# A change to a kernel

A Trainium2 kernel in raw Bass. Each change is traced through the code before it is run; then its result is given, and at the end why.

## The inputs

From the reference program:

~~~python
D_MODEL = 1024
BATCH = 1
SEQ = 128
DEPTH = 2
DEC_BATCH = 1
DEC_SEQ = 256
PAST_LEN = 128
GRID_W = 64
N_HEADS = 8
N_KV_HEADS = 2
HEAD_DIM = 64
GQA_GROUP = N_HEADS // N_KV_HEADS
AXIS_ROPE_DIM = HEAD_DIM // 2
ROPE_THETA = 10000.0
Q_BLOCK = 128
ATT_Q = N_HEADS * HEAD_DIM
ATT_KV = N_KV_HEADS * HEAD_DIM
CONV_CH = 512
CONV_K = 31
FOURIER_GROUPS = 4
FOURIER_GROUP_CH = 128
FOURIER_CH = FOURIER_GROUPS * FOURIER_GROUP_CH
SGU_GROUPS = 4
SGU_GROUP_CH = 128
SGU_CH = SGU_GROUPS * SGU_GROUP_CH
CHUNK = 128
FFN_DIM = 2816
N_SUBLAYERS = 3
N_MOD = 3 * N_SUBLAYERS
EVEN_IN = ATT_Q + 2 * ATT_KV + 2 * CONV_CH
EVEN_OUT = ATT_Q + CONV_CH
ODD_IN = FOURIER_CH + 2 * SGU_CH
ODD_OUT = FOURIER_CH + SGU_CH
N_EVEN = (DEPTH + 1) // 2
N_ODD = DEPTH // 2
RMS_EPS = 1e-6
LN_EPS = 1e-5
kernel_name = 'hybrid_diffusion_prefix_trunk_step'
_drawn_inputs = setup_inputs
def setup_inputs(seed: int = 0) -> dict:
    key = jax.random.key(seed)
    ks = jax.random.split(key, 25)
    def nrm(k, shape, s):
        return jax.random.normal(k, shape, jnp.float32) * s
    return {
        'x_prompt': nrm(ks[0], (BATCH, SEQ, D_MODEL), 1.0),
        'x_sample': nrm(ks[1], (DEC_BATCH, DEC_SEQ, D_MODEL), 1.0),
        'cache_k': nrm(ks[2], (DEC_BATCH, N_EVEN, PAST_LEN, N_KV_HEADS, HEAD_DIM), 1.0),
        'cache_v': nrm(ks[3], (DEC_BATCH, N_EVEN, PAST_LEN, N_KV_HEADS, HEAD_DIM), 1.0),
        'c': nrm(ks[4], (DEC_BATCH, D_MODEL), 1.0),
        'c_ctx': nrm(ks[5], (D_MODEL,), 1.0),
        'w_mod': nrm(ks[6], (DEPTH, D_MODEL, N_MOD * D_MODEL), 0.3 * D_MODEL ** -0.5),
        'b_mod': nrm(ks[7], (DEPTH, N_MOD * D_MODEL), 0.01),
        'norm_g': 1.0 + nrm(ks[8], (DEPTH, N_SUBLAYERS, D_MODEL), 0.05),
        'ffn_w_in': nrm(ks[9], (DEPTH, 2, D_MODEL, 2 * FFN_DIM), D_MODEL ** -0.5),
        'ffn_w_out': nrm(ks[10], (DEPTH, 2, FFN_DIM, D_MODEL), FFN_DIM ** -0.5),
        'ev_w_in': nrm(ks[11], (N_EVEN, D_MODEL, EVEN_IN), D_MODEL ** -0.5),
        'ev_w_out': nrm(ks[12], (N_EVEN, EVEN_OUT, D_MODEL), EVEN_OUT ** -0.5),
        'q_norm_g': 1.0 + nrm(ks[13], (N_EVEN, HEAD_DIM), 0.05),
        'k_norm_g': 1.0 + nrm(ks[14], (N_EVEN, HEAD_DIM), 0.05),
        'conv_w': nrm(ks[15], (N_EVEN, CONV_K, CONV_CH), CONV_K ** -0.5),
        'conv_b': nrm(ks[16], (N_EVEN, CONV_CH), 0.01),
        'conv_norm_g': 1.0 + nrm(ks[17], (N_EVEN, CONV_CH), 0.05),
        'conv_norm_b': nrm(ks[18], (N_EVEN, CONV_CH), 0.01),
        'od_w_in': nrm(ks[19], (N_ODD, D_MODEL, ODD_IN), D_MODEL ** -0.5),
        'od_w_out': nrm(ks[20], (N_ODD, ODD_OUT, D_MODEL), ODD_OUT ** -0.5),
        'sgu_norm_g': 1.0 + nrm(ks[21], (N_ODD, SGU_CH), 0.05),
        'sgu_norm_b': nrm(ks[22], (N_ODD, SGU_CH), 0.01),
        'sgu_w': nrm(ks[23], (N_ODD, SGU_GROUPS, CHUNK, CHUNK), CHUNK ** -0.5),
        'sgu_b': 1.0 + nrm(ks[24], (N_ODD, SGU_GROUPS, CHUNK), 0.01),
    }
def setup_inputs(seed=0):
    import zlib
    import numpy as np
    out = dict(_drawn_inputs(seed))
    spreads = {}
    factors = {'cache_k': 8.0,
     'cache_v': 8.0,
     'b_mod': 3.836,
     'q_norm_g': 8.0,
     'conv_b': 8.0,
     'conv_norm_g': 8.0,
     'conv_norm_b': 8.0,
     'sgu_norm_g': 8.0,
     'sgu_norm_b': 8.0,
     'sgu_b': 8.0}
    for name, (base, spread) in spreads.items():
        noise = np.random.default_rng([zlib.crc32(name.encode()), seed]).standard_normal(out[name].shape)
        drawn = base * np.exp(spread * noise) if base else spread * noise
        out[name] = __import__('jax').numpy.asarray(drawn.astype(out[name].dtype))
    for name, factor in factors.items():
        out[name] = (out[name] * factor).astype(out[name].dtype)
    return out
~~~

## The kernel

This version passes the check below. Parts that the changes do not touch are left out, as marked.

~~~python
from contextlib import ExitStack
import numpy as np
import concourse.bass as bass
import concourse.mybir as mybir
FP32 = mybir.dt.float32
F32R = mybir.dt.float32r
ALU = mybir.AluOpType
ACT = mybir.ActivationFunctionType
AX = mybir.AxisListType
P = 128
D_MODEL, CTX, LAT, PAST = 1024, 128, 256, 128
TOK = CTX + LAT
TT = TOK // P
SEGS = [(0, 0, CTX), (1, CTX, TOK)]
KT = D_MODEL // P
FFN = 2816
FT = FFN // P
HEADS, KV_HEADS, HD = 8, 2, 64
# ... lines 19 to 30 left out
RMS_EPS, LN_EPS = 1e-6, 1e-5
# ... lines 32 to 40 left out
FFN_OUT_UNITS = FT // 2
FFN_UNITS = FT + FFN_OUT_UNITS
# ... lines 43 to 63 left out
B_BMOD, B_CONV_B = 0, MODT
B_CN_G, B_CN_B, B_SN_G, B_SN_B = (B_CONV_B + CT * i for i in range(1, 5))
# ... lines 66 to 69 left out
def shape_constants():
    ident = np.eye(P, dtype=np.float32)
    swap = ident.reshape(P // 2, 2, P)[:, ::-1].reshape(P, P)
# ... lines 73 to 87 left out
    return (ident, np.ascontiguousarray(rope, dtype=np.float32), np.ascontiguousarray(fourier, dtype=np.float32))
# ... lines 89 to 115 left out
def modulation_pairs(w_mod):
    w = w_mod[0, :, 0:2 * D_MODEL].reshape(KT, P, 2, KT, P).transpose(3, 1, 0, 2, 4)
# ... lines 118 to 120 left out
def modulation_rows(w_mod):
    w = w_mod.transpose(0, 2, 1).reshape(2 * MODT, P, D_MODEL)[FIRST_TILES:]
    return np.ascontiguousarray(w, dtype=np.float32)
def build(nc, cache_k, cache_v, c, c_ctx, sgu_w, sgu_b, k_ident, k_rope, k_fourier, w_units, w_pairs, w_rows,
          x_cols, cond_cols, cols_a, cols_b, conv_cols, y_cols, new_cache_k, new_cache_v):
    ctx = ExitStack()
    with ctx:
        def sb(name, shape, dt=FP32, stack=ctx):
            return stack.enter_context(nc.sbuf_tensor(name, shape, dt))
        def sem(name):
            return ctx.enter_context(nc.semaphore(name))
# ... lines 132 to 135 left out
        w_hi = sb("w_hi", [P, RING, UNIT], F32R)
        m_raw = sb("m_raw", [P, MRING, UNIT])
        x = sb("x", [P, KT, TOK])
        a_hi = sb("a_hi", [P, KT, TOK], F32R)
        a_lo = sb("a_lo", [P, KT, TOK], F32R)
# ... lines 141 to 146 stand in the diff
        cond = sb("cond", [P, KT, COND_ROWS])
        cond_raw = sb("cond_raw", [P, 2 * KT])
        mod_pick = sb("mod_pick", [P, 2])
        mod_part = sb("mod_part", [P, 2, PAIR])
        scale_bias = sb("scale_bias", [P, KT])
# ... lines 152 to 155 left out
        stat = sb("stat", [P, 32])
        stat_row = sb("stat_row", [P, 32])
        warm = sb("warm", [P, 16])
        glu = sb("glu", [P, 1, TOK])
        r = ExitStack()
        h_hi = sb("h_hi", [P, FT, TOK], F32R, r)
        h_lo = sb("h_lo", [P, FT, TOK], F32R, r)
# ... lines 163 to 169 stand in the diff
        r.close()
        r = ExitStack()
        e_diag = sb("e_diag", [P, TT, P], stack=r)
        taps_buf = sb("taps_buf", [P, TAP_BUFS, CONV_N], stack=r)
        padded = sb("padded", [P, CT, PAD_N], stack=r)
# ... lines 175 to 207 left out
        ps = ctx.enter_context(nc.psum_tensor("ps", [P, 8, 512], FP32))
        raw_in = [sem(f"raw_in{i}") for i in range(RING)]
        hi_done = sem("hi_done")
        lo_done = sem("lo_done")
        unit_done = sem("unit_done")
        pair_in = [sem(f"pair_in{k}") for k in range(KT)]
        mod_used = sem("mod_used")
        tile_in = [sem(f"tile_in{i}") for i in range(TRING)]
        half_used, tile_used = sem("half_used"), sem("tile_used")
        rows_in, silu_rows = sem("rows_in"), sem("silu_rows")
        part_copied = sem("part_copied")
        cols_done = sem("cols_done")
        first_mods = sem("first_mods")
        first_sums = sem("first_sums")
        const_in, cond_in = sem("const_in"), sem("cond_in")
        x_in = [sem(f"x_in{h}") for h in range(2)]
        vectors_in = sem("vectors_in")
        setup = sem("setup")
        pick_ready = sem("pick_ready")
# ... lines 227 to 234 stand in the diff
        silu_done, h_hi_done = sem("silu_done"), sem("h_hi_done")
        prod_done, h_ready = sem("prod_done"), sem("h_ready")
        out_done = sem("out_done")
        e_in, e_zero, sig_done, glu_done, conv_done = (
            sem(n) for n in ("e_in", "e_zero", "sig_done", "glu_done", "conv_done"))
        qk_copied, qk_sq_done, qk_stat, qk_ms, qk_root, qk_wide_done, qk_bc, qk_normed = (
            sem(n) for n in ("qk_copied", "qk_sq_done", "qk_stat", "qk_ms", "qk_root", "qk_wide_done",
                             "qk_bc", "qk_normed"))
        swap_done, roped, e_t, e_tc, kdup_done, cache_out = (
            sem(n) for n in ("swap_done", "roped", "e_t", "e_tc", "kdup_done", "cache_out"))
        score_done, max_done, exp_done, prob_done, pt_done, pt_copied, pv_done = (
            sem(n) for n in ("score_done", "max_done", "exp_done", "prob_done", "pt_done", "pt_copied", "pv_done"))
        mix_hi, mix_ready = sem("mix_hi"), sem("mix_ready")
        tap_ready, tap_added = sem("tap_ready"), sem("tap_added")
        ln_mean_done, ln_xc, ln_sq, ln_stat, ln_ms, ln_root, ln_diag, ln_bc, ln_y = (
            sem(n) for n in ("ln_mean_done", "ln_xc", "ln_sq", "ln_stat", "ln_ms", "ln_root",
                             "ln_diag", "ln_bc", "ln_y"))
        ln_out = sem("ln_out")
        conv_summed, v_summed = sem("conv_summed"), sem("v_summed")
        ln_added = sem("ln_added")
        o_in, o_copied, o_t, o_tc, o_z_done, o_z_copied, o_sgu, o_bias, o_four = (
            sem(n) for n in ("o_in", "o_copied", "o_t", "o_tc", "o_z_done", "o_z_copied", "o_sgu", "o_bias",
# ... lines 257 to 264 left out
        def mod_rows(b):
            return m_raw[:, b // 2, b % 2 * D_MODEL:(b % 2 + 1) * D_MODEL]
        def cond_row(cnd):
            return mod_rows(TRING + cnd)
# ... lines 269 to 273 left out
        def _(sp):
            def load_unit(u, i=0):
                sp.wait_ge(unit_done, u + 1 + RING * i)
                sp.dma_start(w_raw[:, slot(u), :].unsqueeze(1),
# ... lines 278 to 280 left out
            def load_tile(n, i=0):
                sp.wait_ge(tile_used, n + 1 + sum(STEP_TILES) * i)
                sp.dma_start(mod_rows(n % TRING).unsqueeze(1),
                             w_rows[bass.ds(n + sum(STEP_TILES) * i, 1)].rearrange("t p n -> p t n")
                             ).then_inc(tile_in[n % TRING], 16)
            def load_ffn(s):
                u0, n = UNIT0[s], TILE0[s]
                if s == 0:
                    load_unit(u0)
                    load_pair(0)
                    load_pair(1)
                    load_unit(u0 + 1)
                    for k in range(2, KT):
                        load_pair(k)
                    load_unit(u0 + 2)
# ... lines 296 to 298 left out
                    for cnd, src in enumerate((c_ctx.unsqueeze(0), c)):
                        sp.dma_start(cond_row(cnd), src.to_broadcast([P, D_MODEL])).then_inc(rows_in, 16)
                else:
                    load_unit(u0)
                    load_unit(u0 + 1)
                    load_unit(u0 + 2)
# ... lines 305 to 308 left out
                for rounds, with_tiles in ((TILE_LOOPS[s], True), (LOOPS - TILE_LOOPS[s], False)):
                    if rounds:
                        with sp.Fori(0, rounds) as i:
                            for b in range(RING):
                                load_unit(u0 + 3 + RING * done + b, i)
# ... lines 314 to 318 left out
                for j, tiles in enumerate(TILES_OUT[s]):
                    load_unit(u0 + FT + 1 + j)
# ... lines 321 to 324 left out
            sp.dma_start(ident[:], k_ident).then_inc(const_in, 16)
# ... lines 326 to 343 left out
            for j in range(M1_UNITS):
                load_unit(u + j)
                if j == 3:
# ... lines 347 to 350 left out
                    for g in range(CT):
                        sp.dma_start(bs[:, g, :], sgu_b[0, g:g + 1, :].to_broadcast([P, P])).then_inc(o_in, 16)
            load_ffn(5)
            for d in range(KT):
                sp.wait_ge(x_ready, KT * N_SUB + d + 1)
                sp.dma_start(y_cols[:, d, :], x[:, d, :]).then_inc(out_done, 16)
            sp.wait_ge(out_done, 16 * KT)
            sp.wait_ge(cache_out, 32)
        @block.gpsimd
        def _(pool):
# ... lines 361 to 366 stand in the diff
                    if n > 1 or d > 1:
                        pool.wait_ge(acc_done, (ADDED - 1) * (n - 1) + d - 1)
                    first = n_sq[:, 0, :] if d == 1 else n_acc[:]
                    nc.gpsimd.tensor_tensor(n_acc[:], first, n_sq[:, d, :], ALU.add).then_inc(acc_done, 1)
# ... lines 371 to 379 left out
            for m, j in enumerate(POOL_TILES):
                acc = conv[:, j, :]
                for k in range(1, CONV_K):
# ... lines 383 to 386 left out
                    nc.gpsimd.tensor_tensor(acc, acc, taps_buf[:, n % TAP_BUFS, :], ALU.add).then_inc(tap_added, 1)
            pool.wait_ge(tap_added, len(POOL_TILES) * (CONV_K - 1))
            def add_channel_squares(m, sq):
                for j in range(1, CT):
# ... lines 391 to 393 left out
                    nc.gpsimd.tensor_tensor(sq[:, 0, :], sq[:, 0, :], sq[:, j, :], ALU.add).then_inc(ln_added, 1)
# ... lines 395 to 398 left out
            pool.wait_ge(acc_done, (ADDED - 1) * 4)
            for j in range(1, CT):
# ... lines 401 to 403 left out
                nc.gpsimd.tensor_tensor(o_vn[:, 0, 0:TOK], o_v[:, 0, :] if j == 1 else o_vn[:, 0, 0:TOK], o_v[:, j, :],
                                        ALU.add).then_inc(v_summed, 1)
            pool.wait_ge(v_summed, CT - 1)
            add_channel_squares(1, o_sq)
            pool.wait_ge(ln_added, 2 * (CT - 1))
# ... lines 409 to 415 stand in the diff
                nc.scalar.activation(cond[:, :, i:i + 1], cond_raw[:, i * KT:(i + 1) * KT].unsqueeze(2),
                                     ACT.Silu).then_inc(cond_ready, 1)
            def split(u, i=0):
                act.wait_ge(raw_in[slot(u)], 16 * (u // RING + 1) + 16 * i)
                act.wait_ge(unit_done, u + 1 + RING * i)
                nc.scalar.activation(w_hi[:, slot(u), :], w_raw[:, slot(u), :], ACT.Copy).then_inc(hi_done, 1)
            def preload(n, func):
                nc.scalar.activation(warm[:, n:n + 1], ones[:, 0:1], func)
# ... lines 424 to 433 stand in the diff
                        act.wait_ge(full_done, 2 * (KT * n + d) + cnd + 1)
                        nc.scalar.activation(a_hi[:, d, lo:hi], n_full[:, d, lo:hi], ACT.Identity,
                                             bias=m_shift[:, n, d, cnd:cnd + 1]).then_inc(a_hi_done, 1)
            def ffn(s):
                u0, f = UNIT0[s], FFN_AT[s]
                def step(t, b, i):
                    if u0 + t:
                        split(u0 + t + 2, i)
                    act.wait_ge(unit_done, RING + u0 + t + 1 + RING * i)
# ... lines 443 to 452 left out
                split(u0 + FT + 2)
                ahead = min(FFN_UNITS - FT - 2, UNITS - (u0 + FT + 3))
                with act.Fori(0, ahead // RING) as i:
                    for b in range(RING):
                        split(u0 + FT + 3 + b, i)
                for b in range(ahead // RING * RING, ahead):
                    split(u0 + FT + 3 + b)
                if s < 5:
                    split(u0 + FFN_UNITS + 1)
            norm_stats(0)
# ... lines 463 to 468 left out
            for cnd in range(2):
                nc.scalar.activation(cond_row(cnd), cond_row(cnd), ACT.Silu).then_inc(silu_rows, 1)
            ffn(0)
            norm_stats(1)
# ... lines 473 to 479 left out
            def tap_products(m, k0, k1):
                j = POOL_TILES[m]
                for k in range(k0, k1):
                    w = conv_wt[:, j, k:k + 1]
                    src = padded[:, j, k:k + CONV_N]
                    if k == 0:
                        act.wait_ge(glu_done, j + 1)
                        nc.scalar.activation(conv[:, j, :], src, ACT.Identity, scale=w,
                                             bias=vec_b[:, B_CONV_B + j:B_CONV_B + j + 1]).then_inc(tap_ready, 1)
# ... lines 489 to 492 left out
                    nc.scalar.activation(taps_buf[:, n % TAP_BUFS, :], src, ACT.Copy, scale=w).then_inc(tap_ready, 1)
# ... lines 494 to 498 left out
            for n in range(2, 5):
# ... lines 500 to 502 left out
                for h in range(2):
# ... lines 504 to 507 left out
                    if tile is not None:
                        act.wait_ge(qk_copied, m + 1)
                        nc.scalar.activation(qk_sq[:, tile, :], dst, ACT.Square).then_inc(qk_sq_done, 1)
# ... lines 511 to 518 left out
            nc.scalar.activation(stat_row[:, 0:30], stat[:, 0:30], ACT.Sqrt).then_inc(qk_root, 1)
# ... lines 520 to 534 left out
            for m in range(PAIR_STEPS + 1):
                if m < PAIR_STEPS:
# ... lines 537 to 542 left out
                    for h in range(2):
                        n = 2 * m + h
                        ins = nc.scalar.activation(probs(m)[:, h, 0:width], ps[:, SCORE_BANK[m % 2] + h, 0:width], ACT.Exp,
                                                   bias=smaxn[:, n:n + 1], scale=HD ** -0.5, accum_out=ssum[:, n:n + 1])
# ... lines 547 to 567 left out
            def layer_norm_root(m, src):
                for j in range(CT):
                    act.wait_ge(ln_xc, CT * m + j + 1)
                    nc.scalar.activation(qk_sq[:, j, :] if m == 0 else o_sq[:, j, :], src[:, j, :],
                                         ACT.Square).then_inc(ln_sq, 1)
                act.wait_ge(ln_ms, m + 1)
                nc.scalar.activation(stat_row[:, 0:TT], stat[:, 0:TT], ACT.Sqrt).then_inc(ln_root, 1)
# ... lines 575 to 577 left out
            for j in range(CT):
                act.wait_ge(ln_y, j + 1)
                nc.scalar.activation(qk[:, j, :], qk_sq[:, j, :], ACT.Silu, bias=vec_b[:, B_CN_B + j:B_CN_B + j + 1],
                                     scale=vec_b[:, B_CN_G + j:B_CN_G + j + 1]).then_inc(ln_out, 1)
# ... lines 582 to 595 left out
            for j in range(6):
# ... lines 597 to 602 left out
                if j == 2:
                    for k in range(CT):
                        act.wait_ge(ln_xc, CT + k + 1)
                        nc.scalar.activation(o_sq[:, k, :], o_v[:, k, :], ACT.Square).then_inc(ln_sq, 1)
                if j == 4:
                    act.wait_ge(ln_ms, 2)
                    nc.scalar.activation(stat_row[:, 0:TT], stat[:, 0:TT], ACT.Sqrt).then_inc(ln_root, 1)
            for j in range(CT):
                act.wait_ge(ln_y, CT + j + 1)
                nc.scalar.activation(o_v[:, j, :], o_sq[:, j, :], ACT.Identity, bias=vec_b[:, B_SN_B + j:B_SN_B + j + 1],
                                     scale=vec_b[:, B_SN_G + j:B_SN_G + j + 1]).then_inc(ln_out, 1)
# ... lines 614 to 619 left out
            for tt in range(TT):
                act.wait_ge(o_t, tt + 2)
                nc.scalar.activation(o_vn[:, tt, :], ps[:, O_VBANK[tt], :], ACT.Copy).then_inc(o_tc, 1)
            split(u + 8)
            for g in range(CT):
                act.wait_ge(o_four, g + 1)
                for _, lo, hi in SEGS:
                    nc.scalar.activation(a_hi[:, g, lo:hi], ps[:, 4 + g, lo:hi], ACT.Copy,
                                         scale=float((hi - lo) * P) ** -0.5).then_inc(mix_hi, 1)
# ... lines 629 to 634 left out
            norm_stats(5)
# ... lines 636 to 638 left out
        def _(dve):
            self_n = [0]
            def mark(ins):
                ins.then_inc(dve_self, 1)
                self_n[0] += 1
                return self_n[0]
            def split(u, i=0):
                dve.wait_ge(hi_done, u + 1 + RING * i)
                nc.vector.tensor_tensor(w_lo[:, slot(u), :], w_raw[:, slot(u), :], w_hi[:, slot(u), :].bitcast(FP32),
                                        ALU.subtract).then_inc(lo_done, 1)
# ... lines 649 to 653 left out
            def first_modulation(k):
                dve.wait_ge(cols_done, k + 1)
                nc.vector.tensor_scalar(m_shift[:, 0, k, :], ps[:, 7, 0:2], vec_a[:, A_BMOD + k:A_BMOD + k + 1], None, ALU.add)
                nc.vector.tensor_scalar(m_scale[:, 0, k, :], ps[:, 7, 2:4], scale_bias[:, k:k + 1],
                                        vec_a[:, A_NORM_G + k:A_NORM_G + k + 1], ALU.add, ALU.mult).then_inc(first_mods, 1)
            def mod_tile(n, i=0):
# ... lines 660 to 663 left out
                for cnd, out, done in ((0, row_products(), half_used), (1, mod_rows(n % TRING), tile_used)):
                    nc.vector.scalar_tensor_tensor(
                        out, mod_rows(n % TRING), 1.0, cond_row(cnd), ALU.mult, ALU.mult,
                        accum_out=mod_cols[:, bass.ds(FIRST_TILES + n + step * i, 1), cnd]).then_inc(done, 1)
            def mod_ready(tiles):
                dve.wait_ge(tile_used, TRING + tiles - FIRST_TILES)
            def bias(s, which):
                layer, m = s // 3, 3 * (s % 3) + which
                v, base = (vec_a, A_BMOD) if layer == 0 else (vec_b, B_BMOD)
                return v[:, base + m * KT:base + (m + 1) * KT].unsqueeze(2).to_broadcast([P, KT, 2])
# ... lines 674 to 676 left out
            def modulation_in(s):
                mod_ready((3 * s + 2) * KT)
                mark(nc.vector.tensor_tensor(m_shift[:, s], raw_mod(s, 0), bias(s, 0), ALU.add))
                dve.wait_ge(dve_self, mark(nc.vector.tensor_tensor(m_scale[:, s], raw_mod(s, 1), bias(s, 1), ALU.add)))
                g = vec_a[:, A_NORM_G + s * KT:A_NORM_G + (s + 1) * KT].unsqueeze(2).to_broadcast([P, KT, 2])
                dve.wait_ge(dve_self, mark(nc.vector.scalar_tensor_tensor(
                    m_scale[:, s], m_scale[:, s], 1.0, g, ALU.add, ALU.mult)))
            def modulation_gate(s):
                mod_ready(3 * (s + 1) * KT)
                n = mark(nc.vector.tensor_tensor(m_gate[:, s], raw_mod(s, 2), bias(s, 2), ALU.add))
                dve.wait_ge(dve_self, n)
                if s % 3 != 1:
                    dve.wait_ge(dve_self, mark(nc.vector.tensor_scalar(m_gate[:, s], m_gate[:, s], 0.5, None, ALU.mult)))
            def residual(s, d):
# ... lines 691 to 707 stand in the diff
            def low(n, d):
                for cnd, lo, hi in SEGS:
                    dve.wait_ge(a_hi_done, 2 * (KT * n + d) + cnd + 1)
                    ins = nc.vector.scalar_tensor_tensor(a_lo[:, d, lo:hi], n_full[:, d, lo:hi],
                                                         m_shift[:, n, d, cnd:cnd + 1],
# ... lines 713 to 723 stand in the diff
                def step(t, b, i, tiles):
                    if u0 + t:
                        split(u0 + t + 2, i)
                    dve.wait_ge(silu_done, FT * f + t + 1 + RING * i)
                    nc.vector.tensor_tensor(glu[:, 0, :], glu[:, 0, :], ps[:, 2 * b + 1, 0:TOK],
                                            ALU.mult).then_inc(prod_done, 1)
# ... lines 730 to 748 left out
                n += sum(STEP_TILES) * TILE_LOOPS[s]
                for j, tiles in enumerate(TILES_OUT[s]):
                    if u0 + FT + 2 + j < UNITS:
                        split(u0 + FT + 2 + j)
                    for _ in range(tiles):
# ... lines 754 to 763 stand in the diff
                    else:
                        dve.wait_ge(unit_done, RING + u0 + FFN_UNITS)
                    residual(s, d)
            dve.sem_inc(lo_done, RING)
            dve.sem_inc(tile_used, TRING)
# ... lines 769 to 771 left out
            nc.vector.tensor_reduce(mod_pick[:], ident[:].rearrange("p (a b) -> p b a", a=4)[:, 0:2, :], axis=AX.X,
                                    op=ALU.add).then_inc(pick_ready, 1)
            for h in range(2):
                dve.wait_ge(x_in[h], 16)
                dve.sem_inc(x_ready, KT // 2)
            dve.wait_ge(vectors_in, 16)
            dve.wait_ge(dve_self, mark(nc.vector.tensor_scalar(
                scale_bias[:], vec_a[:, A_BMOD + KT:A_BMOD + 2 * KT], 1.0, None, ALU.add)))
            for d in range(1, KT):
                dve.wait_ge(sq_done, d + 1)
                if d > 1:
# ... lines 783 to 794 stand in the diff
            first_modulation(1)
            dve.wait_ge(first_mods, 2)
            scaled(0, 1)
            low(0, 1)
            part_copy(2)
            split(1)
            first_modulation(2)
            for k in range(2, KT):
                dve.wait_ge(first_mods, k + 1)
                scaled(0, k)
                if k + 1 < KT:
                    part_copy(k + 1)
                low(0, k)
                if k + 1 < KT:
                    first_modulation(k + 1)
# ... lines 810 to 816 stand in the diff
            def taps(j, k0, k1):
                for k in range(k0, k1):
                    if k == 0:
                        ins = nc.vector.tensor_scalar(conv[:, j, :], padded[:, j, 0:CONV_N], conv_wt[:, j, 0:1],
                                                      vec_b[:, B_CONV_B + j:B_CONV_B + j + 1], ALU.mult, ALU.add)
                    else:
                        dve.wait_ge(dve_self, tap_at[j])
                        ins = nc.vector.scalar_tensor_tensor(conv[:, j, :], padded[:, j, k:k + CONV_N],
                                                             conv_wt[:, j, k:k + 1], conv[:, j, :], ALU.mult, ALU.add)
                    if k < CONV_K - 1:
                        tap_at[j] = mark(ins)
                    else:
                        ins.then_inc(conv_done, 1)
            def glu_mul(j):
                dve.wait_ge(sig_done, j + 1)
                dve.wait_ge(e_zero, 1)
                for sgm, lo, hi in SEGS:
                    ins = nc.vector.tensor_tensor(padded[:, j, PAD_AT[sgm]:PAD_AT[sgm] + hi - lo],
                                                  e_sig[:, j % 2, lo:hi], ps[:, GLU_BANK[j], lo:hi], ALU.mult)
# ... lines 836 to 850 left out
            nc.vector.tensor_scalar(stat[:, 0:NS], ps[:, 6, 0:NS], 1.0 / HD, RMS_EPS, ALU.mult, ALU.add).then_inc(qk_ms, 1)
            dve.wait_ge(qk_root, 1)
            dve.wait_ge(dve_self, mark(nc.vector.reciprocal(stat_row[:, 0:NS], stat_row[:, 0:NS])))
            nc.vector.tensor_copy(qk_wide[:], stat_row[:, 0:NS].unsqueeze(2).to_broadcast([P, NS, HD])).then_inc(qk_wide_done, 1)
# ... lines 855 to 857 left out
            for j in range(QT + 1):
                dve.wait_ge(qk_bc, j + 1)
                col = B_QG if j < QT else B_KG
                nc.vector.scalar_tensor_tensor(qk[:, j, :], qk[:, j, :], vec_b[:, col:col + 1], ps[:, BC_BANKS[j], 0:TOK],
                                               ALU.mult, ALU.mult).then_inc(qk_normed, 1)
            dve.wait_ge(e_in, 48)
            dve.wait_ge(qk_normed, QT + 1)
            a = mark(nc.vector.tensor_tensor(rot[:], qk[:, :, CTX:], rope[:, R_COS:R_COS + LAT].unsqueeze(1)
                                             .to_broadcast([P, QT + 1, LAT]), ALU.mult))
            dve.wait_ge(dve_self, a)
            dve.wait_ge(swap_done, 1)
            for lo, hi, bank in SWAP_BANKS:
                n = hi - lo
                a = mark(nc.vector.tensor_tensor(qk[:, lo:hi, CTX:], ps[:, bank, 0:n * LAT].rearrange("p (c b) -> p c b", c=n),
                                                 rope[:, R_SIN:R_SIN + LAT].unsqueeze(1).to_broadcast([P, n, LAT]), ALU.mult))
            dve.wait_ge(dve_self, a)
            nc.vector.tensor_tensor(qk[:, :, CTX:], qk[:, :, CTX:], rot[:], ALU.add).then_inc(roped, 1)
# ... lines 875 to 878 left out
            def attention(m):
                width = CTX if m % TT == 0 else LAT + PAST
# ... lines 881 to 883 left out
                a = mark(nc.vector.tensor_reduce(smax[:, at], ps[:, bank:bank + 2, 0:width], axis=AX.X, op=ALU.max))
                dve.wait_ge(dve_self, a)
                nc.vector.tensor_scalar(smaxn[:, at], smax[:, at], -(HD ** -0.5), None, ALU.mult).then_inc(max_done, 1)
            def normalize(m):
                width = CTX if m % TT == 0 else LAT + PAST
                dve.wait_ge(exp_done, m + 1)
                dve.wait_ge(dve_self, mark(nc.vector.reciprocal(srec[:, 2 * m:2 * m + 2], ssum[:, 2 * m:2 * m + 2])))
                for h in range(2):
                    buf = probs(m)[:, h, 0:width]
                    ins = nc.vector.tensor_scalar(buf, buf, srec[:, 2 * m + h:2 * m + h + 1], None, ALU.mult)
# ... lines 894 to 915 left out
            dve.wait_ge(dve_self, mark(nc.vector.tensor_tensor(conv_sum(), conv[:, 0, :], conv[:, 1, :], ALU.add)))
            dve.wait_ge(dve_self, mark(nc.vector.tensor_tensor(conv_sum(), conv_sum(), conv[:, 2, :], ALU.add)))
            dve.wait_ge(tap_added, len(POOL_TILES) * (CONV_K - 1))
            nc.vector.tensor_tensor(conv_sum(), conv_sum(), conv[:, 3, :], ALU.add).then_inc(conv_summed, 1)
            def layer_norm(m, src, dst, sq, at):
                dve.wait_ge(ln_mean_done, m + 1)
                for j in range(CT):
                    for sgm, lo, hi in SEGS:
                        ins = nc.vector.tensor_tensor(dst[:, j, lo:hi], src[:, j, at[sgm]:at[sgm] + hi - lo],
                                                      ps[:, 4, lo:hi], ALU.subtract)
                    ins.then_inc(ln_xc, 1)
            def layer_norm_scale(m, bank, diag):
                dve.wait_ge(ln_stat, m + 1)
                nc.vector.tensor_scalar(stat[:, 0:TT], ps[:, bank, 0:TT], 1.0 / CONV_CH, LN_EPS, ALU.mult, ALU.add).then_inc(ln_ms, 1)
                dve.wait_ge(ln_root, m + 1)
                dve.wait_ge(dve_self, mark(nc.vector.reciprocal(stat[:, 8:8 + TT], stat_row[:, 0:TT])))
                for tt in range(TT):
                    ins = nc.vector.tensor_scalar(diag[:, tt, :], ident[:], stat[:, 8 + tt:9 + tt], None, ALU.mult)
# ... lines 934 to 941 left out
            for j in range(CT):
                nc.vector.tensor_tensor(qk_sq[:, j, :].rearrange("p (a b) -> p a b", a=TT),
                                        qk[:, j, :].rearrange("p (a b) -> p a b", a=TT),
                                        ps[:, 4:4 + TT, TOK:], ALU.mult).then_inc(ln_y, 1)
# ... lines 946 to 949 left out
            modulation_in(2)
            for d in range(KT):
                if d % 4 < 3:
                    dve.wait_ge(y_done, (KT - 1) + (d // 4) * 3 + d % 4 + 1)
# ... lines 954 to 966 stand in the diff
            split(u + 3)
            split(u + 4)
            layer_norm(1, o_v, o_v, o_sq, [0, CTX])
            split(u + 5)
# ... lines 971 to 974 left out
            for j in range(CT):
                nc.vector.tensor_tensor(o_sq[:, j, :], o_v[:, j, :], ps[:, 4, 0:TOK], ALU.mult).then_inc(ln_y, 1)
            split(u + 8)
            for g in range(CT):
                dve.wait_ge(mix_hi, 2 * QT + 2 * g + 2)
                for _, lo, hi in SEGS:
                    ins = nc.vector.scalar_tensor_tensor(a_lo[:, g, lo:hi], ps[:, 4 + g, lo:hi], float((hi - lo) * P) ** -0.5,
                                                         a_hi[:, g, lo:hi].bitcast(FP32), ALU.mult, ALU.subtract)
# ... lines 983 to 985 left out
            for g in range(CT):
                dve.wait_ge(o_sgu, g + 1)
                a = mark(nc.vector.tensor_tensor(o_sq[:, g, :].rearrange("p (a b) -> p a b", a=TT),
                                                 ps[:, g, 0:TOK].rearrange("p (a b) -> p a b", a=TT),
                                                 bs[:, g:g + 1, :].to_broadcast([P, TT, P]), ALU.add))
                dve.wait_ge(dve_self, a)
                dve.wait_ge(o_copied, 12)
                nc.vector.tensor_tensor(o_sq[:, g, :], o_sq[:, g, :], o_u[:, g, :], ALU.mult).then_inc(o_bias, 1)
# ... lines 994 to 1001 left out
            modulation_in(5)
            for d in range(KT):
                if d % 4 < 3:
                    dve.wait_ge(y_done, 3 * (KT - 1) + 6 + (d // 4) * 3 + d % 4 + 1)
# ... lines 1006 to 1012 stand in the diff
        def _(pe):
            mm = nc.tensor.matmul
            def three(out, whi, wlo, mhi, mlo, start, stop):
                mm(out, whi, mhi, start=start, stop=False)
                mm(out, whi, mlo, start=False, stop=False)
                return mm(out, wlo, mhi, start=False, stop=stop)
# ... lines 1019 to 1049 left out
            def mod_sums(k):
# ... lines 1051 to 1053 left out
                for t in range(KT):
                    j = t % 4
                    ins = mm(ps[32 * j:32 * j + 32, SUM_BANK[k % 2], 0:PAIR], cond[:, t, :],
                             first_pair(k)[:, t * PAIR:(t + 1) * PAIR], start=t < 4, stop=t >= 4)
                ins.then_inc(mod_used, 1)
            def mod_columns(k):
# ... lines 1060 to 1062 left out
                for q in range(PAIR_TILES):
                    ins = mm(ps[:, 7, 2 * q:2 * q + 2], mod_part[:, k % 2, q * P:(q + 1) * P], mod_pick[:], start=True, stop=True)
                ins.then_inc(cols_done, 1)
            def token_sums(out, src, k, last):
                for tt in range(TT):
                    ins = mm(out[:, tt:tt + 1], src[:, tt * P:(tt + 1) * P], ones[:, 0:1], start=(k == 0 and tt == 0),
                             stop=last, skip_group_check=True)
                return ins
            def spread(bank, diag):
                for tt in range(TT):
# ... lines 1073 to 1087 stand in the diff
            def norm(n):
                norm_sums(n)
                keep_busy(BUSY_SUMS)
                norm_spread(n)
                keep_busy(BUSY_SPREAD)
            def ffn(s):
                u0, f = UNIT0[s], FFN_AT[s]
                def step(t, i):
                    pe.wait_ge(prod_done, FT * f + t + 1 + RING * i)
                    in_unit(u0 + t, 2 * (t % RING), i)
                if s:
                    first_units(u0, (0, 2), s)
# ... lines 1100 to 1114 left out
                out_unit(u0 + FT, 0, 0, True)
                pe.wait_ge(h_ready, 1 + FT * (f + 1))
                rounds = (FFN_OUT_UNITS - 2) // RING
                with pe.Fori(0, rounds) as i:
                    for b in range(RING):
                        out_unit(u0 + FT + 1 + b, 1 + b, i)
                for t in range(1 + RING * rounds, FFN_OUT_UNITS - 1):
                    out_unit(u0 + FT + t, t, 0)
                u = u0 + FFN_UNITS - 1
# ... lines 1124 to 1130 left out
            def proj_out(u, kt0, d0, last, ready, beside=None):
# ... lines 1132 to 1138 left out
                                    a_hi[:, kt0 + k, :], a_lo[:, kt0 + k, :], not last and k == 0, last and k == 3)
                    if last:
                        ins.then_inc(y_done if d < 3 else unit_done, 1)
                    if d == 2 and beside is not None:
                        beside()
# ... lines 1144 to 1150 stand in the diff
            token_sums(ps[:, 0, :], n_acc[:], 0, True).then_inc(stat_done, 1)
            keep_busy(BUSY_SUMS)
            norm_spread(0)
            pe.wait_ge(cond_ready, 2)
            mod_sums(0)
# ... lines 1156 to 1183 left out
            def qk_sums(j):
                pe.wait_ge(qk_sq_done, (j + 1) % (QT + 1) + 1)
                for tt in range(TT):
                    n = 2 * (TT * j + tt)
                    ins = mm(ps[:, 6, n:n + 2], qk_sq[:, j, tt * P:(tt + 1) * P], pick_half[:], start=True, stop=True)
# ... lines 1189 to 1197 left out
            nc.tensor.transpose(ps[:, 2, 0:P], ck_nat[:], ident[:])
            for tt in range(TT):
                ins = nc.tensor.transpose(ps[:, 3, tt * P:(tt + 1) * P], v_raw[:, tt * P:(tt + 1) * P], ident[:])
# ... lines 1201 to 1207 left out
            for j in range(QT + 1):
                for tt in range(TT):
                    n = 2 * (TT * j + tt)
                    ins = mm(ps[:, BC_BANKS[j], tt * P:(tt + 1) * P], qk_wide[:, n:n + 2, :].rearrange("p a b -> p (a b)"),
                             ident[:], start=True, stop=True)
                ins.then_inc(qk_bc, 1)
            pe.wait_ge(qk_normed, 3)
            for lo, hi, bank in SWAP_BANKS:
                for j in range(lo, hi):
                    pe.wait_ge(qk_normed, j + 1)
                    ins = mm(ps[:, bank, (j - lo) * LAT:(j - lo + 1) * LAT], rope[:, R_SWAP:R_SWAP + P], qk[:, j, CTX:],
                             start=True, stop=True)
            ins.then_inc(swap_done, 1)
            nc.tensor.transpose(ps[:, 3, 0:P], qk[:, QT, 0:CTX], ident[:]).then_inc(e_t, 1)
# ... lines 1222 to 1226 left out
            def scores(m):
                j, tt = m // TT, m % TT
# ... lines 1229 to 1246 left out
            def values(m):
                j, tt = m // TT, m % TT
# ... lines 1249 to 1271 left out
            def variances(m, sq, bank):
                pe.wait_ge(ln_added, (CT - 1) * (m + 1))
                token_sums(ps[:, bank, :], sq[:, 0, :], 0, True).then_inc(ln_stat, 1)
# ... lines 1275 to 1297 left out
            means(o_vn[:, 0, 0:TOK], [0, CTX])
# ... lines 1299 to 1304 left out
            spread(4, o_diag).then_inc(ln_bc, 1)
            pe.wait_ge(o_in, 16 * (2 + CT))
            for n in range(2 * TT):
                tt, h = n // 2, n % 2
# ... lines 1309 to 1312 left out
                for gg in range(2):
                    ins = mm(ps[:, O_ZBANK[n], gg * 2 * P:(gg + 1) * 2 * P], o_f[:, 2 * h + gg, tt * P:(tt + 1) * P],
# ... lines 1315 to 1317 left out
            for g in range(CT):
                ins = nc.tensor.transpose(ps[:, 6, g * P:(g + 1) * P], ws_nat[:, g, :], ident[:])
# ... lines 1320 to 1322 left out
            for tt in range(TT):
                for j in range(CT):
                    ins = nc.tensor.transpose(ps[:, O_VBANK[tt], j * P:(j + 1) * P], o_v[:, j, tt * P:(tt + 1) * P], ident[:])
# ... lines 1326 to 1328 left out
            for g in range(CT):
                for cs in range(2):
                    z = slice(g * 2 * P + cs * P, g * 2 * P + (cs + 1) * P)
                    mm(ps[:, 4 + g, 0:CTX], o_z[:, 0, z], fourier[:, F_CTX + cs * P:F_CTX + (cs + 1) * P],
                       start=cs == 0, stop=cs == 1)
                for cs in range(2):
                    z = slice(g * 2 * P + cs * P, g * 2 * P + (cs + 1) * P)
                    for lt in range(2):
                        at = F_LAT + (2 * lt + cs) * LAT
                        ins = mm(ps[:, 4 + g, CTX:TOK], o_z[:, 1 + lt, z], fourier[:, at:at + LAT],
# ... lines 1339 to 1341 left out
            for g in range(CT):
                for tt in range(TT):
                    ins = mm(ps[:, g, tt * P:(tt + 1) * P], o_vn[:, tt, g * P:(g + 1) * P], ws_t[:, g, :], start=True, stop=True)
# ... lines 1345 to 1352 left out
FFN_AT = {0: 0, 2: 1, 3: 2, 5: 3}
M_Y = {0: 0, 2: 6, 3: 6, 5: 12}
O_BANK = [0, 2, 6, 0, 2, 6]
O_ZBANK = [0, 1, 2, 3, 5, 0]
O_VBANK = [7, 1, 2]
GLU_BANK = [0, 6, 4, 6]
QKV_BANK = {2: 2, 3: 4, 4: 0}
BC_BANKS = [0, 1, 2, 3, 7]
# ... lines 1361 to 1367 stand in the diff
BC_BANK = [5, 5, 7, 7, 7, 7]
_INS = ["cache_k", "cache_v", "c", "c_ctx", "sgu_w", "sgu_b"]
_VECTORS = ["b_mod", "norm_g", "conv_b", "conv_norm_g", "conv_norm_b", "sgu_norm_g", "sgu_norm_b", "q_norm_g", "k_norm_g"]
_PROJECTIONS = ["ffn_w_in", "ffn_w_out", "ev_w_in", "ev_w_out", "od_w_in", "od_w_out"]
_OUTS = [(P, KT, TOK), (1, 1, CTX, KV_HEADS, HD), (1, 1, CTX, KV_HEADS, HD)]
def kernel(**inputs):
    import concourse.bacc as bacc
    from concourse.bass_utils import run_bass_kernel_spmd
    nc = bacc.Bacc("TRN2", target_bir_lowering=False, num_devices=1, dynamic_dma_scratch_size=2048)
# ... lines 1377 to 1398 left out
    y = np.ascontiguousarray(y.transpose(2, 1, 0)).reshape(1, TOK, D_MODEL)
    return y[:, :CTX], y[:, CTX:], new_cache_k, new_cache_v
~~~

## The check

Each version is built for the chip and then run in the instruction-level simulator with its race detector on. The run must end, and the outputs must be finite and agree with the reference within bounds. A version can fail by a data race, a semaphore race, a deadlock, NaN or inf, wrong values, a read of memory that it has not written, or a refusal by the build. The simulator fills memory that was never written with NaN and refuses most reads of bytes that still belong to an earlier tile.

## Change 1, to the kernel above

~~~diff
--- before.py
+++ after.py
@@ -141,6 +141,7 @@
         ident = sb("ident", [P, P])
         ones = sb("ones", [P, P])
         ones_mean = sb("ones_mean", [P, P])
+        eps = sb("eps", [P, 1])
         vec_a = sb("vec_a", [P, A_ROWS])
         vec_b = sb("vec_b", [P, B_ROWS])
         conv_wt = sb("conv_wt", [P, CT, CONV_K])
@@ -163,7 +164,6 @@
         r.close()
         r = ExitStack()
         n_sq = sb("n_sq", [P, KT, TOK], stack=r)
-        n_diag = sb("n_diag", [P, TT, P], stack=r)
         n_acc = sb("n_acc", [P, TOK], stack=r)
         n_full = sb("n_full", [P, KT, TOK], stack=r)
         p_raw = sb("p_raw", [P, KT - MRING, UNIT], stack=r)
@@ -227,8 +227,9 @@
         cond_ready = sem("cond_ready")
         x_ready = sem("x_ready")
         y_done = sem("y_done")
-        sq_done, stat_done, ms_done, root_done, diag_done, bc_done = (
-            sem(n) for n in ("sq_done", "stat_done", "ms_done", "root_done", "diag_done", "bc_done"))
+        half_ready = sem("half_ready")
+        sq_done, stat_done, root_done, rms_done, bc_done = (
+            sem(n) for n in ("sq_done", "stat_done", "root_done", "rms_done", "bc_done"))
         full_done, a_hi_done, a_ready = sem("full_done"), sem("a_hi_done"), sem("a_ready")
         dve_self = sem("dve_self")
         acc_done = sem("acc_done")
@@ -361,6 +362,7 @@
             nc.gpsimd.memset(cond[:], 0.0).then_inc(setup, 1)
             nc.gpsimd.memset(ones[:], 1.0).then_inc(setup, 1)
             nc.gpsimd.memset(ones_mean[:], 1.0 / CONV_CH).then_inc(setup, 1)
+            nc.gpsimd.memset(eps[:], RMS_EPS).then_inc(setup, 1)
             def add_squares(n):
                 for d in range(1, ADDED):
                     pool.wait_ge(sq_done, KT * n + d + 1)
@@ -409,7 +411,7 @@
             add_squares(5)
         @block.scalar
         def _(act):
-            act.wait_ge(setup, 2)
+            act.wait_ge(setup, 4)
             nc.scalar.activation(warm[:, 15:16], ones[:, 0:1], ACT.Silu)
             act.wait_ge(cond_in, 16)
             for i in range(2):
@@ -424,10 +426,18 @@
             def norm_stats(n):
                 preload(n, ACT.Sqrt)
                 for d in range(KT):
-                    act.wait_ge(x_ready, KT * n + d + 1)
-                    nc.scalar.activation(n_sq[:, d, :], x[:, d, :], ACT.Square).then_inc(sq_done, 1)
-                act.wait_ge(ms_done, n + 1)
-                nc.scalar.activation(stat[:, 4:4 + TT], stat[:, 0:TT], ACT.Sqrt).then_inc(root_done, 1)
+                    pieces = [(0, TOK)]
+                    if n and d == KT - 1:
+                        act.wait_ge(half_ready, n)
+                        pieces = [(0, CTX), (CTX, TOK)]
+                    for lo, hi in pieces:
+                        if lo or len(pieces) == 1:
+                            act.wait_ge(x_ready, KT * n + d + 1)
+                        ins = nc.scalar.activation(n_sq[:, d, lo:hi], x[:, d, lo:hi], ACT.Square)
+                    ins.then_inc(sq_done, 1)
+                act.wait_ge(stat_done, n + 1)
+                nc.scalar.activation(stat[:, 4:4 + TT], ps[:, 0, 0:TT], ACT.Sqrt, scale=1.0 / D_MODEL,
+                                     bias=eps[:]).then_inc(root_done, 1)
             def norm(n, d0=0, d1=KT):
                 for d in range(d0, d1):
                     for cnd, lo, hi in SEGS:
@@ -691,17 +701,15 @@
                 for cnd, lo, hi in SEGS:
                     ins = nc.vector.scalar_tensor_tensor(x[:, d, lo:hi], ps[:, d, lo:hi], m_gate[:, s, d, cnd:cnd + 1],
                                                          x[:, d, lo:hi], ALU.mult, ALU.add)
+                    if d == KT - 1 and cnd == 0:
+                        ins.then_inc(half_ready, 1)
                 ins.then_inc(x_ready, 1)
-            def norm_stats(n):
-                dve.wait_ge(stat_done, n + 1)
-                nc.vector.tensor_scalar(stat[:, 0:TT], ps[:, 0, 0:TT], 1.0 / D_MODEL, RMS_EPS,
-                                        ALU.mult, ALU.add).then_inc(ms_done, 1)
+            def inverse_rms(n):
                 dve.wait_ge(root_done, n + 1)
-                dve.wait_ge(dve_self, mark(nc.vector.reciprocal(stat[:, 8:8 + TT], stat[:, 4:4 + TT])))
-                nc.vector.tensor_tensor(n_diag[:], ident[:].unsqueeze(1).to_broadcast([P, TT, P]),
-                                        stat[:, 8:8 + TT].unsqueeze(2).to_broadcast([P, TT, P]), ALU.mult).then_inc(diag_done, 1)
+                nc.vector.reciprocal(stat[:, 8:8 + TT], stat[:, 4:4 + TT]).then_inc(rms_done, 1)
             def scaled(n, d):
                 for cnd, lo, hi in SEGS:
+                    dve.wait_ge(bc_done, 2 * n + cnd + 1)
                     nc.vector.scalar_tensor_tensor(n_full[:, d, lo:hi], ps[:, BC_BANK[n], lo:hi],
                                                    m_scale[:, n, d, cnd:cnd + 1], x[:, d, lo:hi],
                                                    ALU.mult, ALU.mult).then_inc(full_done, 1)
@@ -713,11 +721,12 @@
                                                          a_hi[:, d, lo:hi].bitcast(FP32), ALU.add, ALU.subtract)
                 ins.then_inc(a_ready, 1)
             def norm(n):
-                dve.wait_ge(bc_done, n + 1)
-                for d in range(KT + 1):
+                scaled(n, 0)
+                low(n, 0)
+                for d in range(1, KT + 1):
                     if d < KT:
                         scaled(n, d)
-                    if d >= 1:
+                    if d >= 2:
                         low(n, d - 1)
             def ffn(s):
                 u0, f, n = UNIT0[s], FFN_AT[s], TILE0[s]
@@ -754,10 +763,10 @@
                         mod_tile(n)
                         n += 1
                 if s < 5:
-                    split(u0 + FFN_UNITS + 1)
+                    modulation_in(s + 1)
                 modulation_gate(s)
                 if s < 5:
-                    modulation_in(s + 1)
+                    split(u0 + FFN_UNITS + 1)
                 for d in range(KT):
                     if d < KT - 1:
                         dve.wait_ge(y_done, (KT - 1) * f + M_Y[s] + d + 1)
@@ -783,12 +792,11 @@
                     dve.wait_ge(first_sums, d - 1)
                 nc.vector.tensor_tensor(n_acc[:], n_sq[:, 0, :] if d == 1 else n_acc[:], n_sq[:, d, :],
                                         ALU.add).then_inc(first_sums, 1)
-            norm_stats(0)
+            inverse_rms(0)
             part_copy(0)
             split(0)
             first_modulation(0)
             part_copy(1)
-            dve.wait_ge(bc_done, 1)
             dve.wait_ge(first_mods, 1)
             scaled(0, 0)
             low(0, 0)
@@ -810,7 +818,7 @@
             split(2)
             dve.wait_ge(vectors_in, 48)
             ffn(0)
-            norm_stats(1)
+            inverse_rms(1)
             norm(1)
             u = UNIT0[1]
             tap_at = {}
@@ -954,13 +962,13 @@
                 else:
                     dve.wait_ge(unit_done, RING + u + 10 + d // 4)
                 residual(1, d)
-            norm_stats(2)
+            inverse_rms(2)
             norm(2)
             ffn(2)
-            norm_stats(3)
+            inverse_rms(3)
             norm(3)
             ffn(3)
-            norm_stats(4)
+            inverse_rms(4)
             norm(4)
             u = UNIT0[4]
             split(u + 2)
@@ -1006,7 +1014,7 @@
                 else:
                     dve.wait_ge(unit_done, RING + u + 9 + d // 4)
                 residual(4, d)
-            norm_stats(5)
+            inverse_rms(5)
             norm(5)
             ffn(5)
         @block.tensor
@@ -1073,15 +1081,19 @@
                     ins = mm(ps[:, bank, tt * P:(tt + 1) * P], ones[:], diag[:, tt, :], start=True, stop=True)
                 return ins
             def norm_sums(n):
-                for d in range(ADDED, KT):
-                    pe.wait_ge(sq_done, KT * n + d + 1)
-                    token_sums(ps[:, 0, :], n_sq[:, d, :], d - ADDED, False)
-                keep_busy(2)
+                pe.wait_ge(sq_done, KT * n + ADDED + 1)
+                token_sums(ps[:, 0, :], n_sq[:, ADDED, :], 0, False)
                 pe.wait_ge(acc_done, (ADDED - 1) * n)
-                token_sums(ps[:, 0, :], n_acc[:], 1, True).then_inc(stat_done, 1)
+                token_sums(ps[:, 0, :], n_acc[:], 1, False)
+                pe.wait_ge(sq_done, KT * n + KT)
+                token_sums(ps[:, 0, :], n_sq[:, KT - 1, :], 2, True).then_inc(stat_done, 1)
             def norm_spread(n):
-                pe.wait_ge(diag_done, n + 1)
-                spread(BC_BANK[n], n_diag).then_inc(bc_done, 1)
+                pe.wait_ge(rms_done, n + 1)
+                for tt in range(TT):
+                    ins = mm(ps[:, BC_BANK[n], tt * P:(tt + 1) * P], stat[:, 8 + tt:9 + tt].to_broadcast([P, P]), ident[:],
+                             start=True, stop=True)
+                    if tt != 1:
+                        ins.then_inc(bc_done, 1)
             def keep_busy(n):
                 for _ in range(n):
                     mm(ps[:, IDLE_BANK, 0:P], ones[:], ident[:], start=True, stop=True)
@@ -1144,7 +1156,7 @@
                 if not last:
                     ins.then_inc(unit_done, 1)
             pe.sem_inc(unit_done, RING)
-            pe.wait_ge(setup, 3)
+            pe.wait_ge(setup, 4)
             pe.wait_ge(const_in, 16)
             keep_busy(BUSY_OPENING)
             pe.wait_ge(first_sums, KT - 1)
@@ -1361,7 +1373,7 @@
 SWAP_BANKS = [(0, 2, 2), (2, 4, 0), (4, 5, 1)]
 ADDED = KT - 2
 BUSY_OPENING = 22
-IDLE_BANK, BUSY_SUMS, BUSY_SPREAD = 1, 5, 8
+IDLE_BANK, BUSY_SUMS, BUSY_SPREAD = 1, 2, 6
 SCORE_BANK = [4, 2]
 PAIR_STEPS = QT * TT
 SUM_BANK = [6, 4]
~~~

### Trace

1. The diff, in order.
- `eps` [P,1] is a new SBUF tensor, and `n_diag` leaves the norm region, so `n_acc`, `n_full`, `p_raw` move down one 384-float row.
- Semaphores: `half_ready` is added, `ms_done`/`diag_done` go, `rms_done` comes.
- Pool: memset of `eps`, fourth `setup` increment. ACT waits `setup` 4 instead of 2.
- ACT `norm_stats`: the last channel tile is squared in two pieces; the Sqrt reads `ps[:, 0, 0:TT]` with scale and bias.
- DVE: `residual` increments `half_ready`; `inverse_rms` replaces `norm_stats`; `scaled` waits `bc_done` 2n+cnd+1; `norm` is reordered; `modulation_in` moves before `modulation_gate`, and the split after it.
- PE: `norm_sums` order, `norm_spread` from a broadcast `stat` column with two `bc_done` increments, `setup` 4, smaller busy counts.

2. `eps` and `setup`. Pool increments after `cond`, `ones`, `ones_mean`, `eps`: 1, 2, 3, 4. `act.wait_ge(setup, 4)` and `pe.wait_ge(setup, 4)` cover all four, so `eps` is written before any Sqrt. An ACTIVATE takes a [P,1] SBUF bias and an fp32 PSUM input, so the operands are legal. sqrt(sum/1024 + 1e-6) equals the old two-step value.

3. Region layout. The first 22 rows are `h_hi`. `n_sq` holds rows 0-7, `n_acc` row 8, `n_full` rows 9-16. Could an early square hit an `h_hi` row that PE still reads? The piece `n_sq[:, 7, 0:128]` is written after `half_ready`, which follows the DVE instruction that consumed bank 7 after the last product. Returning FFN writes follow all `a_ready`, which follow the norm reads. The waits for the even and odd regions are partly left out; no printed line exposes a conflict there.

4. The halved square. `residual` runs once per s = 0..5, so at norm n the wait `half_ready >= n` asks for s = n-1: n=1 wants 1, n=3 wants 3, n=5 wants 5. The increment is attached to cnd 0, columns 0:128. Piece (0,128) reads those columns. Piece (128,384) has lo = 128, hence waits `x_ready` 8n+8. For n=0 there is one piece and the ordinary wait. `sq_done` sits on the last piece; ACT is strict FIFO, and the total stays eight per norm.

5. `norm_sums`. ADDED = 6. The wait `KT*n + 7` covers tile 6; `acc_done >= 5n` covers pool's five additions for tiles 0-5; `KT*n + 8` covers tile 7. Flags: start only at k=0, tt=0, clearing bank 0's written bits; tt=1,2 of k=0 overwrite, then k=1 and k=2 accumulate. All eight tiles are counted once. Bank 0 was last read by residual d=0, well before tile 6's square. Norm 0 still uses its own single call over the DVE-built `n_acc`. This closes.

6. `stat`. PE `stat_done` → ACT writes 4:7 → `root_done` → DVE writes 8:11 → `rms_done` → PE reads 8:11. The next overwrite of 8:11 follows DVE's waits on the final `bc_done` of that norm. The dropped `dve_self` wait had guarded the DVE's own read of 8:11 when building `n_diag`; that read is gone. ACT's read of bank 0 precedes PE's next bank-0 work through `rms_done`, and `keep_busy` uses bank 1.

7. The matmul `stat[:, 8+tt:9+tt].to_broadcast([P, P])` against `ident`: lhsT[k,m] = r[k], so out[m,n] = r[n], as ones times the diagonal gave. Both operands are fp32 in SBUF, and the stationary's column step is 0. The Trainium skill prints no prohibition of that step, but does not say it is measured. The value is right.

8. Order on DVE. `norm`: scaled 0, low 0; d=1: scaled 1; d=2: scaled 2, low 1; ...; d=8: low 7. Eight each. low 0 waits `a_hi_done`, which ACT gives from `full_done` of scaled 0; no cycle. Moving `modulation_in(s+1)` earlier only waits on `tile_used`, which DVE itself incremented in finished loops; its tile count exceeds the gate's. The delayed split is for the next sublayer's unit, not for the products that the residuals await. No hang follows.

9. `bc_done`. PE issues for tt = 0, 1, 2 into `ps[:, BC_BANK[n], tt*128:(tt+1)*128]`, incrementing when `tt != 1`. Values go 2n+1 after columns 0:128 and 2n+2 after 256:384; tt=1 is covered since matmuls complete in order. `scaled` reads 0:128 for cnd 0 at 2n+1 and 128:384 for cnd 1 at 2n+2. Bytes are always written before they are read.

10. But is the bank quiet during the cnd 0 read? All three matmuls write one bank over all 128 partitions. Take n=1: bank 5. DVE runs `inverse_rms(1)`, then `norm(1)` → `scaled(1, 0)`. Its only new wait is `bc_done >= 3`, met when tt=0 completes. DVE then reads `ps[:, 5, 0:128]`. PE has matmuls for 128:256 and 256:384 of bank 5 queued directly behind, with no wait between them. Nothing orders those writes after the read or before it.

11. The Trainium skill's PSUM page states that a TensorE write and a VectorE read of one bank and quadrant at once raise `PSUM_COLLISION`, disjoint columns included, and that the guard must be by bank × quadrant rather than by address. Here the quadrants are all four on both sides. Before the change, `bc_done` rose once, after the whole spread, so every read came after every write.

12. Could another wait order it? For n=0, `first_mods >= 1` lies between: DVE's `first_modulation(0)` waits `cols_done`, which PE raises after `norm_spread(0)` in program order, so norm 0 is safe. For n=1..5, m_scale comes from an earlier `modulation_in`, and x from DVE itself, so no later PE increment intervenes. `m_scale`, `x` and `rms_done` give nothing after tt=1 or tt=2. The overlap stands, in bank 5 at n=1 and bank 7 from n=2. Timing also favours it: two matmuls remain when the semaphore releases DVE.

13. Other same-bank pairs. ACT's `norm` reads `n_full` in SBUF, not the bank. `residual` d=7 reads bank 7 while PE's sums go to bank 0. The Sqrt reads bank 0 while PE keeps busy in bank 1. These are clear.

14. Weighing. Counts, values and initialisation close. The unresolved risks are the zero-step stationary (small) and whether the detector works by bank when the columns are disjoint. The concrete fault is `scaled(1, 0)` reading bank 5 beside the unordered PE writes of tt=1 and tt=2, first met in norm 1. The forecast is a data race of the PSUM bank kind.

Verdict before the run: it fails with a data race (chance of passing: 21 in 100).

### Result

The version failed with a data race.

~~~text
PsumBankConflict: PSUM bank conflict (core 0): DVE READ(ps) and the earlier PE WRITE(ps) both use PSUM bank 5, partitions 0-31, and nothing orders them: the earlier instruction is PE instruction #1708 and engine DVE is only synchronized with PE instructions through #1706.
Prior Instruction I-5486 :  PE Matmult out=[dt.float32@ps_set+2816:[[4096, 128], [1, 128]]] in=[dt.float32@ident_set:[[128, 128], [1, 128]], dt.float32@stat_set+10:[[32, 128], [0, 128]]] start_tensor_calc=True stop_tensor_calc=True tile_size=(128, 128) tile_position=(0, 0)  update:S[bc_done]++1
Current Instruction I-2888 : DVE TensorScalarPtr wait:S[bc_done]>=3 out=[dt.float32@n_full_set:[[3072, 128], [1, 128]]] in=[dt.float32@ps_set+2560:[[4096, 128], [1, 128]], dt.float32@m_scale_set+16:[[96, 128], [1, 1]], dt.float32@x_set:[[3072, 128], [1, 128]]] op0=AluOpType.mult reverse0=False op1=AluOpType.mult reverse1=False apply_transpose=False is_tensor_scalar_addr=False is_scalar_tensor_tensor=True is_tensor_tensor_scan=False negate_second_output=False  update:S[full_done]++1
~~~

## Trying a fix

Step 10 of the trace found this. PE #1708, reading `stat_set+10` and writing `ps_set+2816`, is the tt=2 matmul; DVE's wait for 3 reaches only #1706, tt=0, before reading `ps_set+2560`. `bc_done` must rise once, after the bank's last write.

~~~diff
--- before.py
+++ after.py
@@ -709,6 +709,6 @@
                 nc.vector.reciprocal(stat[:, 8:8 + TT], stat[:, 4:4 + TT]).then_inc(rms_done, 1)
             def scaled(n, d):
+                dve.wait_ge(bc_done, n + 1)
                 for cnd, lo, hi in SEGS:
-                    dve.wait_ge(bc_done, 2 * n + cnd + 1)
                     nc.vector.scalar_tensor_tensor(n_full[:, d, lo:hi], ps[:, BC_BANK[n], lo:hi],
                                                    m_scale[:, n, d, cnd:cnd + 1], x[:, d, lo:hi],
@@ -1093,6 +1093,5 @@
                     ins = mm(ps[:, BC_BANK[n], tt * P:(tt + 1) * P], stat[:, 8 + tt:9 + tt].to_broadcast([P, P]), ident[:],
                              start=True, stop=True)
-                    if tt != 1:
-                        ins.then_inc(bc_done, 1)
+                ins.then_inc(bc_done, 1)
             def keep_busy(n):
                 for _ in range(n):
~~~

Each spread now increments `bc_done` once, on its tt=2 matmul, so `scaled` at norm n waits for n+1 and starts after all three writes of its bank. The next increment follows a later `rms_done`, so the count cannot run ahead. The broadcast `stat` column, the halved square, the direct Sqrt and the new DVE order stay. The remaining risk is a second fault past norm 1, likely in the region layout or the reordered waits; it seems small. Chance of passing: 85 in 100.

The patched version passed the check.

The run confirms that the check accepts one `bc_done` increment per norm, behind the tt=2 matmul; the patched version was not run on a chip. The patch cures the fault: while a norm's three column tiles share a bank, each read has to be ordered against their writes. It gives up the split increment, and with it the start of `scaled` on the context columns before the spread ends. The two hunks ran only together. That `bc_done` must rise once is too strict: with the two increments kept, a wait for `2 * n + 2` before the first read would also put every read behind the tt=2 matmul; that form was not run.

## Why change 1 failed

The deciding rule is on the PSUM page of the Trainium skill, and the message bears it out: a TensorE write and a VectorE read are kept apart by bank × quadrant, not by address, so disjoint columns do not help. Before the change, `bc_done` rose once, after the whole spread, and DVE waited for that count.

A chip would be harmed if the accesses overlap in time: `PSUM_COLLISION`, status 1004, and mostly wrong data for the colliding read. Not run there.

The trace in hindsight. Steps 10 to 12 decided it. Step 12's claim that norm 0 was ordered through `cols_done` agrees with the printed order on PE, where `norm_spread(0)` comes before `mod_sums(0)`; that `mod_columns(0)` follows is likely, since its call is in left-out lines.

Step 8 is false in "only waits on `tile_used`": `modulation_in` also waits `dve_self` twice. Those are DVE's own marked instructions, so its no-hang conclusion stands. Step 4's "`residual` runs once per s" is also false: it runs eight times per s, but only the d = 7 call raises `half_ready`, once per s, so the counts stand. Step 8's claim that the finished loops had already raised `tile_used` far enough and, as step 3 says itself, the reuse of the odd and even regions rest partly on left-out lines.

The patched version keeps the broadcast `stat` operand, the halved square, the reordered `modulation_in` and the new sums, so the simulator accepts those. The zero-step stationary was not run on a chip.

To carry over. When a change splits one completion increment into several so that a VectorE or ScalarE access can start before TensorE has finished, check that each later TensorE write goes to another PSUM bank or quadrant, or is ordered against that access by some other wait; disjoint columns are not enough.
